# A change to a kernel

A Trainium2 kernel in raw Bass. Each change is traced through the code before it is run; then its result is given, and at the end why.

## The inputs

From the reference program:

~~~python
D_MODEL = 1024
BATCH = 1
SEQ = 256
DEPTH = 1
SB_HEADS = 8
SB_HEAD_DIM = 64
MLA_HEADS = 8
QK_NOPE_DIM = 64
QK_ROPE_DIM = 32
V_HEAD_DIM = 64
Q_LORA_RANK = 256
KV_LORA_RANK = 128
SB_WIDTH = SB_HEADS * SB_HEAD_DIM
MLA_WIDTH = MLA_HEADS * V_HEAD_DIM
D_MIX = SB_WIDTH + MLA_WIDTH
IN_COLS = 3 * SB_WIDTH + Q_LORA_RANK + KV_LORA_RANK + QK_ROPE_DIM
D_FF = 2816
CONV_WIDTH = 3
PLE_DIM = 256
Q_BLOCK = 128
ROPE_THETA = 10000.0
NORM_EPS = 1e-6
MAX_POS_OFFSET = 4096
CHUNK = 64
D_MIX_2 = D_MODEL
C_CONV = D_MIX_2 // 4
CONV_WIDTH_2 = 31
N_HEADS = 8
HEAD_DIM = 64
D_ATT = N_HEADS * HEAD_DIM
D_Q_LAT = 256
D_KV_LAT = 128
IDX_HEADS = 8
IDX_DIM = 64
TOPK_MAX = 256
C_POOL = D_MIX_2 // 4
POOL_WINDOWS = (2, 4, 8, 16)
POOL_GROUP = C_POOL // 4
N_GROUPS = 4
EXPERTS_PER_GROUP = 8
N_EXPERTS = N_GROUPS * EXPERTS_PER_GROUP
D_EXPERT = 512
MOE_BLOCK = 128
EPS = 1e-6
IN_SPLITS = (C_CONV, C_CONV, D_Q_LAT, D_KV_LAT, IDX_HEADS * IDX_DIM, IDX_DIM, IDX_HEADS, C_POOL)
def setup_inputs(seed=0):
    out = dict(first_inputs(seed))
    for name, value in second_inputs(seed + 1).items():
        if name != "x":
            out[name + "_2"] = value
    return out
def setup_inputs(seed=0):
    import zlib
    import numpy as np
    out = dict(_drawn_inputs(seed))
    spreads = {}
    factors = {'conv_b': 6.183,
     'g_ple_gate': 5.526,
     'b_ple_gate': 8.0,
     'norm1_g_2': 8.0,
     'conv_b_2': 52.749,
     'conv_ln_g_2': 8.0,
     'conv_ln_b_2': 50.986,
     'q_norm_g_2': 8.0,
     'kv_norm_g_2': 8.0,
     'w_uq_2': 3.159,
     'w_uk_2': 3.061,
     'pool_scale_2': 5.623,
     'norm2_g_2': 5.33,
     'router_g_b_2': 8.0,
     'router_e_b_2': 8.0}
    for name, (base, spread) in spreads.items():
        noise = np.random.default_rng([zlib.crc32(name.encode()), seed]).standard_normal(out[name].shape)
        drawn = base * np.exp(spread * noise) if base else spread * noise
        out[name] = __import__('jax').numpy.asarray(drawn.astype(out[name].dtype))
    for name, factor in factors.items():
        out[name] = (out[name] * factor).astype(out[name].dtype)
    return out
~~~

## The kernel

This version passes the check below. Parts that the changes do not touch are left out, as marked.

~~~python
import math
import itertools
import concourse.bass as bass
from concourse import mybir
from contextlib import ExitStack
import numpy as np
F32 = mybir.dt.float32
F32R = mybir.dt.float32r
I32 = mybir.dt.int32
ALU = mybir.AluOpType
ACT = mybir.ActivationFunctionType
AX = mybir.AxisListType
S = 256
# ... lines 14 to 56 left out
class Signal:
    def __init__(self, sem, step=1):
        self.sem, self.step, self.value, self.final, self.at = sem, step, 0, 0, {}
    def __getitem__(self, key):
        return (self.sem, self.at[key]) if key in self.at or Program.counted else None
class Issue:
    def __init__(self, ins):
        self.ins = ins
    def then_inc(self, signal, *key):
        signal.value += signal.step
        signal.at[key[0] if len(key) == 1 else key] = signal.value
# ... lines 68 to 90 left out
        return Issue(self.e and self.e.activation(o, i, ACT.Copy, scale=scale))
# ... lines 92 to 121 left out
def build(nc, A, out):
    with ExitStack() as ctx:
# ... lines 124 to 140 left out
        ar = sb("ar", [128, 17408])
# ... lines 142 to 156 left out
        pe_soft, act_soft, dve_soft, pool_soft = signals("soft")
# ... lines 158 to 163 left out
        pe_conv, act_conv, dve_conv, pool_conv = signals("conv")
        pe_out2, act_out2, dve_out2, pool_out2 = signals("out2")
# ... lines 166 to 169 left out
        landed = {n: Signal(sem(f"{n}_in"), 16) for n in (
            ["x0", "x2", "x4", "w0", "w1", "w2", "w4", "w6", "cols", "con", "rcount", "k4", "pos", "p", "brow", "crow"]
            + ["more3", "more6", "more7", "more8", "more9", "again17", "again18", "last0", "last1", "last2", "last3", "last4"])}
# ... lines 173 to 252 left out
        def conv_place(j, part_):
            o = 1024 * (j % 2) + 512 * part_
            return yT[:, o:o + 512]
        def up_bank(j, part_):
            return FB[(2 * j + part_) % 4]
        DOWN_ORDER = [(f, n) for f in range(20) for n in range(2)] + [(f, n) for n in range(2) for f in (20, 21)]
        def down_src(f, n):
            return slot("wdown", f // 4)[:, (f % 4) * 1024 + 512 * n:(f % 4) * 1024 + 512 * n + 512]
        pT, eT, brow = 0, 512, 2560
        GX, GW = (4096, 6144), [8192 + 1024 * k for k in range(6)] + [WP, WP + 1024]
        ZB = {(0, 0): 6, (1, 0): 7, (0, 1): 0, (1, 1): 1}
        def gate_part(n, k):
            return slot("wgate", n)[:, 512 * k:512 * k + 512], fr[:, GW[k]:GW[k] + 512], fr[:, GW[k] + 512:GW[k] + 1024]
        up, cacc, ctmp, qi, kiT, wiT = 0, 576, 1088, 1600, 2624, 2880
        cqn, ckvn, qu, qabs, vd, score = 3136, 3648, 3904, 4928, 6976, 8000
        rel, work, madd, p2, p4, p8, p16 = 8384, 9920, 10304, 10688, 11232, 11776, 12048
        pu, pmx, sA2, wT2, rwo, pwo = 12320, 12864, 13376, 14912, 16448, 16736
        UQ, UK, UV, RW = 0, 1024, 2048, 2560
        ut = misc[:, 128:256]
        upad = ar[:, up:up + 572].rearrange("p (c t) -> p c t", t=286)
        sig = ar[:, ctmp:ctmp + 512]
        acc = [ar[:, cacc + S * c:cacc + S * c + S] for c in range(2)]
        ki, wit, wi = ar[:, kiT:kiT + S], ar[64:72, wiT:wiT + S], misc[:, 80:96]
        sc, wk, ma = ar[:, score:score + 384], ar[:, work:work + 384], ar[:, madd:madd + 384]
        far = ar[0:64, score:score + 384].rearrange("p (c t) -> p c t", t=64)[:, 1:6:4, :]
        m8 = misc[:, 96:112]
        SPANS = ((0, 128, 0), (128, 384, 1))
        puv = ar[:, pu:pu + 544].rearrange("p (c t) -> p c t", t=272)
        mu, cvec = rb[:, 0, :], ar[:, cacc:cacc + 512]
        rw, pw = ar[:, rwo:rwo + 288], ar[:, pwo:pwo + 256]
        rw3 = rw.rearrange("p (k n) -> p k n", n=36)
        gc, gc1, sh = misc[:, 48:56], misc[:, 64:72], mod[:, 24:32]
        rwg = ar[:, ctmp:ctmp + 288]
        rbias = col("router_b", 0, 36)
        rwsh, rsum = ar[:, pwo + 256:pwo + 544], ar[:, pwo + 544:pwo + 580]
        LG, ST = 0, 1
        place = {k: (4 + k // 2, S * (k % 2)) for k in range(4)}
        place.update({4: (6, 0), 5: (2, 0), 6: (7, 0), 7: (3, 0)})
        sums = ar[:, 768:1024]
        TOKB = (2, 3, 4, 5)
        YB = (4, 5, 6, 7)
        HH, HL, HK = 12864, 8384, 15360
        def second_part(j, k):
            n, o = (512 if j < 2 else 72), 512 * k
            p = HK + 72 * k if j == 2 else 3584 + 512 * k if k < 5 else 6656 + 512 * (k - 5)
            return slot("win2", j)[:, o:o + n], fr[:, p:p + n], fr_slots[PLACE["win2", j]][:, o:o + n]
        def key_parts():
            src, lo = (x.rearrange("p (k n) -> p k n", n=512)[:, :, 0:72] for x in (slot("win2", 2), fr_slots[PLACE["win2", 2]][:, :]))
            return src, by(fr[:, HK:HK + 576], 72), lo
        def pview(o, c):
            return ar[:, o:o + 272 * c].rearrange("p (c t) -> p c t", t=272)
        lg = ar[:, 0:72].rearrange("p (j n) -> p j n", n=36)
        taken = [80]
        def alloc(n):
            o = ar[:, taken[0]:taken[0] + 2 * n].rearrange("p (j n) -> p j n", n=n)
            taken[0] += 2 * n
            return o
        gm, goh, gm2, gdiff = alloc(1), alloc(4), alloc(1), alloc(4)
        away, masked, top, few, left, M, key = alloc(4), alloc(32), alloc(8), alloc(8), alloc(32), alloc(32), alloc(32)
        share, gs, denom, G = alloc(32), alloc(1), alloc(1), left
        key2 = key.rearrange("p j n -> p (j n)")
        low, mxc = misc[:, 16:48], misc[:, 80:81]
        assert taken[0] <= 512
        rk = 1
        def bc(m, n):
            return m.broadcast_to([128, 2, n])
        def four(ap):
            return ap.rearrange("p j (g e) -> p j g e", e=8)
        def over_eight(ap):
            return ap.rearrange("p j (g o) -> p j g o", o=1).broadcast_to([128, 2, 4, 8])
        def fours(ap):
            return ap.rearrange("p (e o) -> p e o", o=1).broadcast_to([128, 4, 32])
        S_, SG = 512, 1024
        av, aT, ysb, st = 1536, 2048, 2560, 3584
        sl = aT
        W1, W2_ = bank(0), bank(1)
        FIRST_SLOTS = (0, 4, 1, 5, 2, 6, 3, 7)
        G2ROW, FROW = 5888, 6912
        rco = CON["rcount"][0]
        spare = [sq[:, 1024:2048], ar[:, 16384:17408], con[:, rco:rco + 512], rb.rearrange("p a t -> p (a t)"),
# ... lines 333 to 338 stand in the diff
        END = GROUPS - 1
        ntri_r, nones_r = fr_h[:, 0:128], fr_h[:, 128:256]
        def log_parts(i):
            o = (i % 2) * 768
            return pair(sB, i), fr[:, sA + o:sA + o + 768], fr[:, sB + o:sB + o + 768]
        def choice(base, g):
            o = base + 256 * (g % 2)
            return ar[:, o:o + 256].rearrange("p (j n) -> p j n", j=2)
        def choice_part(base, g, j):
            return choice(base, g)[:, j, :].rearrange("p (e c) -> p e c", c=32)
        def expert(j, lo, n):
            if j not in more:
                return slot("exps", j)[:, lo:lo + n]
            at = 0
            for m in more[j]:
                if at <= lo and lo + n <= at + m.shape[1]:
                    return m[:, lo - at:lo - at + n]
                at += m.shape[1]
        def expert_in(j):
            if j in more:
                return landed[f"again{j}" if j > 11 else f"more{j}"]["all"]
            return loaded("exps", j, int(j in (12, 13, 14)))
        END_PARTS = ((0, 256), (256, 256), (512, 128), (640, 128), (768, 128), (896, 64), (960, 64))
        END_SQUARES = ((0, 0, 256), (1, 256, 256), (3, 512, 256), (4, 768, 128), (6, 896, 128))
        def column_place(i, q, k):
            n = END_PARTS[i][1]
            return 4 * n * q + n * k
        def last_place(i):
            return PLACE["exps", 12 * END + (8, 9, 10, 10, 11, 11, 11)[i]] * SLOT + (0, 0, 0, 2048, 0, 2048, 3072)[i]
        def over_columns(c, q, k, m):
            if c < 2:
                return ((0, 128, column_place(c, q, k) + 128 * m),)
            if c == 2 or m == 0:
                return ((0, 128, 2048 * m + column_place(2, q, k)),)
            return ((0, 64, 2048 + column_place(5, q, k)), (64, 64, 3072 + column_place(6, q, k)))
        def tensor(pe):
            def column_sums(b, squares):
                n = len(squares)
                for k, (x, ready) in enumerate(squares):
                    q = 32 * (k % 4)
                    pe.wait_ge(ready)
                    t = pe.matmul(ps[q:q + 32, b, 0:S], ones[:, 0:32], x, k < 4, k >= n - 4)
                return t
            def idle_products(n, b):
                for _ in range(n):
                    pe.matmul(bank(b, 256, 384), ident, ident, True, True)
            def turned_over(b, r):
                for j in range(2):
                    t = pe.transpose(bank(b, 128 * j, 128 * j + 128), r[:, j:j + 1].broadcast_to([128, 128]), ident)
                return t
            def mod_half(j, kk, *free):
                mod_slot(j, *free, parts=(kk,))
            def mod_slot(j, *free, parts=(0, 1)):
                b = 4 if j > 7 else 5
                pe.wait_ge(loaded("modw", j), pool_mod["cond", j // 10], *free)
                for kk in parts:
                    k = 2 * (j % 4) + kk
                    for q in range(4):
                        t = pe.matmul(ps[32 * q:32 * q + 32, b, :], ar[:, cond + 32 * k:cond + 32 * k + 32],
                                      slot("modw", j)[:, 2048 * kk + 512 * q:2048 * kk + 512 * q + 512],
                                      (j, kk) in ((4, 0), (8, 0), (10, 0)), (j, kk) in ((7, 1), (9, 1), (11, 1)))
                if kk:
                    t.then_inc(pe_mod, "slot", j)
            def mod_total(s, *free):
                pe.wait_ge(dve_mod["sum", s], *free)
                for c in range(4):
                    t = pe.transpose(bank(5, 128 * c, 128 * c + 128), ar[:, modp + 128 * c:modp + 128 * c + 128], ident)
                t.then_inc(pe_mod, "total", s)
            def three_products(o, wh, wl, xh, xl, p, start, stop):
                pe_l, pe_r = (wl if p == 2 else wh), (xl if p == 1 else xh)
                return pe.matmul(o, pe_l, pe_r, start, stop)
            pe.wait_ge(dve_in["zeros"])
            for _ in range(5):
                pe.matmul(half(7, 0), yT[:, 0:128], yT[:, 0:256], True, True)
            for k in range(8):
                pe.wait_ge(landed[("w0", "w1", "w2", "w2", "w4", "w4", "w6", "w6")[k]]["all"], dve_in["h", k])
                for m in range(4):
                    t = pe.matmul(half(4 + m // 2, m % 2), ring[:, 512 * k + 128 * m:512 * k + 128 * m + 128], tile(hT, k),
                                  k == 0 and m % 2 == 0, k == 7)
                t.then_inc(pe_in, "q", k)
# ... lines 419 to 518 left out
            for i in range(2):
                pe.wait_ge(pool_stick["w", i], act_lat["v", 1])
                weighted(i, pair(wT, i), vS, 6).then_inc(pe_stick, "values", i)
# ... lines 522 to 533 left out
            for i in range(4):
# ... lines 535 to 538 left out
                if i == 1:
                    for p in range(2, 4):
                        pe.wait_ge(pool_stick["w", p], dve_lat["q_sin", 2], act_lat["qm", 2])
                        weighted(p, pair(wT, p), vS, 7).then_inc(pe_stick, "values", p)
# ... lines 543 to 546 left out
            def scores(kind, i, q, q2, k, k2, rows):
# ... lines 548 to 551 left out
                t.then_inc(pe_soft, kind, "scores", i)
            def mla_scores(i):
                pe.wait_ge(act_lat["qm", 3], dve_lat["qm", 3], act_lat["km", 3], pool_lat["kr"],
                           act_soft["mla", "turned", i - 2] if i > 1 else act_stick["w", 2 + i])
                scores("mla", i, lambda par: qm + S * (2 * i + par), 0, lambda par: km + S * (2 * i + par), 0, slice(0, 96))
            def dsa_scores(i):
                pe.wait_ge(act_conv["qa", i], dve_conv["ckv"], act_soft["dsa", "turned", i - 2] if i > 1 else dve_conv["dn"] if i else None)
                scores("dsa", i, lambda par: qabs + S * (2 * i + par), 0, lambda par: ckvn, 0, slice(0, 128))
            def turn(kind, i, sbuf):
# ... lines 561 to 566 left out
                t.then_inc(pe_soft, kind, "turn", i)
            def values(kind, i, pbuf, v, *ready):
                pe.wait_ge(act_soft[kind, "turned", i], *ready)
                weighted(i, pbuf, v, OB[i // 2]).then_inc(pe_soft, kind, "values", i)
# ... lines 571 to 585 left out
            values("mla", 0, mla_p[0], vm, dve_lat["vm", 1], dve_lat["qm", 3])
            values("mla", 1, mla_p[1], vm)
# ... lines 588 to 591 left out
            values("mla", 2, mla_p[0], vm, act_wo["root", 0])
            values("mla", 3, mla_p[1], vm)
# ... lines 594 to 767 left out
            for i in range(4):
# ... lines 769 to 774 left out
                t.then_inc(pe_in2, "scores", i)
            def column_root_sums(b, n, at):
                for j in range(2):
                    for k in range(n):
                        o = at + k * S + 128 * j
# ... lines 780 to 783 left out
            t.then_inc(pe_conv, "cq")
            projected(half(6, 0), 2, 512, 384).then_inc(pe_conv, "ckv")
            for j in range(2):
                pe.wait_ge(loaded("win2", 3))
                t = projected(half(7, j), 3, 256, 128 * j)
                if j == 0:
                    pe.wait_ge(act_conv["sq", 0], act_in2["wi"])
                    column_root_sums(5, 2, 0).then_inc(pe_conv, "norm", 0)
                    pe.wait_ge(act_conv["sq", 1])
                    column_root_sums(6, 1, 512).then_inc(pe_conv, "norm", 1)
            t.then_inc(pe_conv, "pool")
            pe.wait_ge(dve_conv["r", 0], act_conv["root", 0])
            turned_over(5, misc[:, 118:120]).then_inc(pe_conv, "over", 0)
            pe.wait_ge(dve_conv["r", 1], act_conv["root", 1])
            turned_over(6, misc[:, 122:124]).then_inc(pe_conv, "over", 1)
            pe.wait_ge(dve_conv["tap", 30, 1], act_in2["relu", 3])
            for k in range(2):
                t = pe.matmul(half(3, 0), ones, tile(ar, k, cacc), k == 0, k == 1)
            t.then_inc(pe_conv, "mu")
            for j in range(2):
                b = 4 if j == 0 else 6
                pe.wait_ge(loaded("wsm2", 0), act_conv["ckv"], dve_conv["ckv"] if j else None)
                for n in range(2):
                    for k in range(2):
                        pe.wait_ge(dve_conv["cq", k])
                        o = UQ + k * 512 + 256 * j + 128 * n
                        t = pe.matmul(half(b, n), slot("wsm2", 0)[:, o:o + 128], tile(ar, k, cqn), k == 0, k == 1)
                t.then_inc(pe_conv, "qu", j)
            pe.wait_ge(act_conv["dsq"], act_conv["mu"])
            column_root_sums(3, 2, 768).then_inc(pe_conv, "norm", 2)
            for i in range(4):
                b = (7, 5, 4, 6)[i]
                pe.wait_ge(act_conv["qu", i // 2], (act_conv["pool"], dve_conv["cq", 1], None, None)[i])
                for par in range(2):
                    h = 2 * i + par
                    t = pe.matmul(half(b, par), slot("wsm2", 0)[:, UK + 128 * h:UK + 128 * h + 128], tile(ar, i, qu), True, True)
                    t.then_inc(pe_conv, "qa", i, par)
            for j in range(2):
                pe.wait_ge(act_conv["qa", j], dve_conv["ckv"])
                pe.matmul(bank((7, 5)[j]), ar[:, ckvn + 128 * j:ckvn + 128 * j + 128], slot("wsm2", 0)[:, UV:UV + 512],
                          True, True).then_inc(pe_conv, "vd", j)
            pe.wait_ge(dve_conv["r", 2], act_conv["root", 2])
            turned_over(3, misc[:, 126:128]).then_inc(pe_conv, "over", 2)
            pe.wait_ge(dve_out2["rsum"], act_conv["qa", 3])
            pe.matmul(ps[:, 6, 0:36], ones, rsum, True, True).then_inc(pe_out2, "rbias")
# ... lines 829 to 841 left out
            pe.wait_ge(pool_conv["rw"], act_conv["vd", 0], pool_conv["pm"])
            for c in range(2):
                t = pe.matmul(half(7, c), pw[:, 128 * c:128 * c + 128], tile(ar, c, pmx), True, True)
                t.then_inc(pe_out2, "pool", c)
            pe.wait_ge(loaded("wout2", 0), act_conv["mix", 1], act_conv["qa", 2])
            mix_parts(0, (0, 1))
            pe.wait_ge(act_conv["vd", 1])
            mix_parts(1, (0, 1))
            turn("dsa", 0, dsa_s[0])
            pe.wait_ge(act_out2["pool", 0])
            mix_parts(0, (6,))
            dsa_scores(2)
            turn("dsa", 1, dsa_s[1])
            values("dsa", 0, dsa_p[0], vd, act_conv["vd", 1], dve_out2["rbias"])
            dsa_scores(3)
            pe.wait_ge(act_out2["pool", 1])
            mix_parts(0, (7,))
            values("dsa", 1, dsa_p[1], vd)
            mix_parts(1, (6, 7))
            turn("dsa", 2, dsa_s[0])
            pe.wait_ge(act_out2["at", 0])
            mix_parts(0, (2, 3))
            values("dsa", 2, dsa_p[0], vd, act_out2["pool", 1])
            turn("dsa", 3, dsa_s[1])
            mix_parts(1, (2, 3))
            values("dsa", 3, dsa_p[1], vd)
# ... lines 868 to 870 left out
            def wout2_tile(k, ks):
# ... lines 872 to 874 left out
                t.then_inc(pe_out2, "tile", k)
            def tile_logits(k):
                pe.wait_ge(dve_out2["x", k])
                for j in range(2):
                    o = k * S + 128 * j
                    t = pe.matmul(ps[:, LG, 36 * j:36 * j + 36], xT[:, o:o + 128], rwg[:, 36 * k:36 * k + 36], k == 0 and j == 0, k == 7)
                t.then_inc(pe_out2, "logits", k)
            pe.wait_ge(act_out2["at", 1])
            for k in range(4):
                wout2_tile(k, (4, 5))
            pe.wait_ge(pool_conv["rwg"])
# ... lines 886 to 906 left out
            pe.wait_ge(dve_out2["squares"])
# ... lines 908 to 1048 left out
        def scalar(act):
# ... lines 1050 to 1089 left out
            def stick_exp(i):
                act.wait_ge(pe_stick["sums", i], pe_stick["values", i - 2] if i > 1 else None)
                act.activation(as2(pair(wT, i)), two(2 * (i % 2)), ACT.Exp).then_inc(act_stick, "w", i)
            def stick_out(p):
                act.wait_ge(pe_stick["values", 2 * p + 1])
# ... lines 1095 to 1156 left out
            def turned(kind, i, p):
                act.wait_ge(pe_soft[kind, "turn", i], pe_soft[kind, "values", i - 2] if i > 1 else None)
                act.copy(as2(p), two(2 * (i % 2))).then_inc(act_soft, kind, "turned", i)
            def out_rounded(n, k):
                src, hi, _ = wo_part(n, k)
                act.wait_ge(loaded("wo", n), pe_soft["mla", "scores", 3])
# ... lines 1163 to 1169 left out
            def mla_out(p):
                o = oT[:, 1024 + 512 * p:1536 + 512 * p]
                act.wait_ge(pe_soft["mla", "values", 2 * p + 1])
# ... lines 1173 to 1365 left out
            def rectified(i):
                act.wait_ge(pe_in2["scores", i], dve_in2["weighed", i - 2] if i > 1 else None)
# ... lines 1368 to 1370 left out
            act.wait_ge(pe_conv["cq"])
# ... lines 1372 to 1374 left out
            act.wait_ge(pe_conv["ckv"])
# ... lines 1376 to 1380 left out
            for i, (b, dim, c) in enumerate(((5, 256, 116), (6, 128, 120))):
                act.wait_ge(pe_conv["norm", i])
                row_root(misc[:, c:c + 2], ps[:, b, 0:2], dim).then_inc(act_conv, "root", i)
            act.wait_ge(pe_conv["pool"], pool_conv["zero"])
            act.copy(puv[:, :, 16:272], by(bank(7), S)).then_inc(act_conv, "pool")
            act.wait_ge(pe_conv["mu"])
            act.copy(mu, half(3, 0), 1.0 / 256).then_inc(act_conv, "mu")
            act.wait_ge(pool_conv["d"])
            act.activation(sq[:, 768:1280], cvec, ACT.Square).then_inc(act_conv, "dsq")
            for j in range(2):
                act.wait_ge(pe_conv["qu", j])
                act.copy(ar[:, qu + 512 * j:qu + 512 * j + 512], bank(4 + 2 * j)).then_inc(act_conv, "qu", j)
            act.wait_ge(pe_conv["norm", 2])
            row_root(misc[:, 124:126], ps[:, 3, 0:2], 256).then_inc(act_conv, "root", 2)
            for i in range(4):
                act.wait_ge(pe_conv["qa", i, 1])
                act.copy(ar[:, qabs + 512 * i:qabs + 512 * i + 512], bank((7, 5, 4, 6)[i])).then_inc(act_conv, "qa", i)
            for j in range(2):
                act.wait_ge(pe_conv["vd", j])
                act.copy(ar[:, vd + 512 * j:vd + 512 * j + 512], bank((7, 5)[j])).then_inc(act_conv, "vd", j)
            act.wait_ge(dve_conv["dn"], dve_conv["cq", 1])
# ... lines 1402 to 1404 left out
            def dsa_out(p):
                act.wait_ge(pe_soft["dsa", "values", 2 * p + 1], dve_conv["ckv"])
                act.copy(yT[:, 512 + 512 * p:1024 + 512 * p], bank(OB[p])).then_inc(act_out2, "at", p)
            shares("dsa", 0, dsa_s[0], 0.125)
            act.wait_ge(pe_out2["pool", 1])
            for c in range(2):
                act.copy(tile(yT, 6 + c), half(7, c), col("pool_scale", c)).then_inc(act_out2, "pool", c)
            shares("dsa", 1, dsa_s[1], 0.125)
            turned("dsa", 0, dsa_p[0])
            turned("dsa", 1, dsa_p[1])
            shares("dsa", 2, dsa_s[0], 0.125)
            dsa_out(0)
            shares("dsa", 3, dsa_s[1], 0.125)
            turned("dsa", 2, dsa_p[0])
            turned("dsa", 3, dsa_p[1])
            dsa_out(1)
            act.tables("sqrt_and_others")
            for k in range(8):
                act.wait_ge(dve_out2["x", k], pool_out2["squares", k - 4] if k > 4 else None)
                act.activation(tile(sq, k % 4) if k else sums, tile(xT, k), ACT.Square).then_inc(act_out2, "xsq", k)
            act.wait_ge(pe_route["cols"])
            row_root(misc[:, 112:114], ps[:, ST, S:S + 2], 1024).then_inc(act_route, "root")
            act.wait_ge(dve_route["rh"], pe_out2["logits", 7])
# ... lines 1428 to 1445 left out
            act.wait_ge(dve_conv["gc"])
# ... lines 1447 to 1473 left out
        def vector(dve):
# ... lines 1475 to 1587 left out
            def maxima(kind, i, s, mask, scale):
                m, s2 = small[:, (i % 2) * 16:(i % 2) * 16 + 16], as2(s)
                dve.wait_ge(pe_soft[kind, "scores", i], pe_soft[kind, "turn", i - 2] if i > 1 else None)
# ... lines 1591 to 1718 left out
            def conv_tap(j, p, d):
                for i in range(2):
                    f = 2 * j + i + 22 * p
                    y, u = conv_place(j, p)[:, S * i:S * i + S], half(up_bank(j, p), i)
                    dve.wait_ge(act_up["base", j, p, 1] if d == 1 else dve_up["tap", j, p, i])
                    dve.scalar_tensor_tensor(y[:, d:S], u[:, 0:S - d], col("conv_w", 44 * (2 - d) + f), y[:, d:S], ALU.mult, ALU.add).then_inc(
                        dve_up, *(("tap", j, p, i) if d == 1 else ("conv", j, p)))
# ... lines 1726 to 1800 left out
            dve.wait_ge(pool_conv["ut"])
            dve.scalar_tensor_tensor(ut, ident, -1000.0, ut, ALU.mult, ALU.add).then_inc(dve_conv, "ut")
# ... lines 1803 to 1823 left out
            dve.wait_ge(act_in2["gate"], pool_conv["pad"])
            t = dve.tensor_tensor(upad[:, :, 30:286], by(bank(0), S), by(sig, S), ALU.mult).then_inc(dve_in2, "glu")
            dve.wait_ge(t)
            for c in range(2):
                dve.tensor_scalar(acc[c], upad[:, c, 0:S], col("conv_k2", 31 * c), col("conv_b2", c), ALU.mult, ALU.add).then_inc(
                    dve_conv, "tap", 0, c)
            for k in range(1, 31):
                for c in range(2):
                    dve.wait_ge(dve_conv["tap", k - 1, c])
                    dve.scalar_tensor_tensor(acc[c], upad[:, c, k:k + S], col("conv_k2", 31 * c + k), acc[c], ALU.mult, ALU.add).then_inc(
                        dve_conv, "tap", k, c)
# ... lines 1835 to 1861 left out
            for i, c in enumerate((116, 120)):
                dve.wait_ge(act_conv["root", i])
                dve.reciprocal(misc[:, c + 2:c + 4], misc[:, c:c + 2]).then_inc(dve_conv, "r", i)
            top_rounds(2)
            dve.wait_ge(pe_conv["over", 0], act_conv["cq"])
            for k in range(2):
                dve.scalar_tensor_tensor(tile(ar, k, cqn), tile(yT, k), col("q_norm", k), half(5, 0), ALU.mult, ALU.mult).then_inc(dve_conv, "cq", k)
            dve.wait_ge(pe_conv["over", 1], act_conv["ckv"])
            dve.scalar_tensor_tensor(ar[:, ckvn:ckvn + S], yT[:, 512:768], col("kv_norm"), half(6, 0), ALU.mult, ALU.mult).then_inc(dve_conv, "ckv")
# ... lines 1871 to 1873 left out
            dve.wait_ge(pool_conv["rwsh"])
            dve.reduce(rsum, rwsh.rearrange("p (k n) -> p n k", n=36), ALU.add).then_inc(dve_out2, "rsum")
            dve.wait_ge(act_conv["root", 2])
            dve.reciprocal(misc[:, 126:128], misc[:, 124:126]).then_inc(dve_conv, "r", 2)
            dve.wait_ge(pe_conv["over", 2], pool_conv["d"])
            dve.tensor_tensor(by(cvec, S), by(cvec, S), wide(half(3, 0), 2), ALU.mult).then_inc(dve_conv, "dn")
            dve.scalar_tensor_tensor(gc, mod[:, 32:40], 1.0, col("norm2_g", 0, 8), ALU.add, ALU.mult).then_inc(dve_conv, "gc")
            dve.wait_ge(pe_out2["rbias"])
            dve.tensor_tensor(rbias, ps[:, 6, 0:36], col("router_b", 0, 36), ALU.add).then_inc(dve_out2, "rbias")
            dsa_s, dsa_mask = [pair(sA2, i) for i in range(2)], ma.rearrange("p (o n) -> p o n", o=1).broadcast_to([128, 2, 384])
            dve.wait_ge(dve_in2["mask"])
            for i in range(2):
                maxima("dsa", i, dsa_s[i], dsa_mask, 0.125)
            for i in range(2):
                shares("dsa", i, dsa_s[i])
            for i in range(2, 4):
                maxima("dsa", i, dsa_s[i % 2], dsa_mask, 0.125)
            for i in range(2, 4):
                shares("dsa", i, dsa_s[i % 2])
            for k in range(8):
                b, o = place[k]
                dve.wait_ge(pe_out2["tile", k | 1 if k < 4 else k])
                dve.scalar_tensor_tensor(tile(xT, k), bank(b, o, o + S), mod[:, 16 + k:17 + k], tile(xT, k), ALU.mult, ALU.add).then_inc(dve_out2, "x", k)
            dve.wait_ge(pool_out2["squares", 6], act_out2["xsq", 7])
            dve.tensor_tensor(sums, sums, tile(sq, 3), ALU.add).then_inc(dve_out2, "squares")
# ... lines 1899 to 1901 left out
            dve.wait_ge(pe_out2["logits", 7], dve_route["rh"], pool_conv["pm"], pool_conv["rwg"])
            for j in range(2):
                t = dve.scalar_tensor_tensor(lg[:, j, :], ps[:, LG, 36 * j:36 * j + 36], r_h[:, j:j + 1], rbias, ALU.mult, ALU.add).then_inc(
# ... lines 1905 to 2009 left out
        def gpsimd(pool):
# ... lines 2011 to 2065 left out
            t = pool.tensor_tensor(ut, ones, ntri, ALU.add).then_inc(pool_conv, "ut")
            t = pool.memset(upad[:, :, 0:30], 0.0).then_inc(pool_conv, "pad")
            pool.wait_ge(t)
            t = pool.memset(by(ar[:, p2:pu + 544], 272)[:, :, 0:16], 0.0).then_inc(pool_conv, "zero")
            w = slot("wsm2", 0)
            pool.wait_ge(t, loaded("wsm2", 0))
            t = pool.tensor_copy(rw, w[:, RW:RW + 288]).then_inc(pool_conv, "rw_copy")
            pool.wait_ge(t)
            t = pool.tensor_copy(pw, w[:, RW + 288:RW + 544]).then_inc(pool_conv, "rw")
            pool.wait_ge(t, dve_mod["mod", 2])
            t = pool.tensor_tensor(rwsh.rearrange("p (k n) -> p k n", n=36), rw3,
                                   sh.rearrange("p (k o) -> p k o", o=1).broadcast_to([128, 8, 36]), ALU.mult).then_inc(pool_conv, "rwsh")
            pool.wait_ge(t, act_conv["mu"])
            t = pool.tensor_tensor(by(cvec, S), by(cvec, S), wide(mu, 2), ALU.subtract).then_inc(pool_conv, "d")
            pool.wait_ge(t, act_conv["pool"])
            t = pool.tensor_tensor(pview(p2, 2)[:, :, 16:272], puv[:, :, 16:272], puv[:, :, 15:271], ALU.add).then_inc(pool_conv, "p2")
            pool.wait_ge(t)
            t = pool.tensor_tensor(pview(p4, 2)[:, :, 16:272], pview(p2, 2)[:, :, 16:272], pview(p2, 2)[:, :, 14:270],
                                   ALU.add).then_inc(pool_conv, "p4")
            q4, q8 = pview(p4, 2)[:, 1:2, :], pview(p8, 1)
            pool.wait_ge(t)
            t = pool.tensor_tensor(q8[:, :, 16:272], q4[:, :, 16:272], q4[:, :, 12:268], ALU.add).then_inc(pool_conv, "p8")
            pool.wait_ge(t)
            t = pool.tensor_tensor(pview(p16, 1)[:, :, 16:272], q8[:, :, 16:272], q8[:, :, 8:264], ALU.add).then_inc(pool_conv, "p16")
            for lo, src, c in ((0, p2, 0), (64, p4, 0), (0, p8, 1), (64, p16, 1)):
                o = CON["rcount"][0] + S * c
                pool.wait_ge(t, landed["rcount"]["all"])
                t = pool.tensor_tensor(ar[lo:lo + 64, pmx + S * c:pmx + S * c + S], ar[lo:lo + 64, src + 16:src + 272],
                                       con[lo:lo + 64, o:o + S], ALU.mult).then_inc(pool_conv, "mean", c)
            pmv = by(ar[:, pmx:pmx + 512], S)
            pool.wait_ge(t)
            t = pool.tensor_tensor(pmv, pmv, puv[:, :, 16:272], ALU.subtract).then_inc(pool_conv, "pm")
            pool.wait_ge(t, dve_conv["gc"], dve_in2["glu"])
            t = pool.tensor_tensor(rwg.rearrange("p (k n) -> p k n", n=36), rw3,
                                   gc.rearrange("p (k o) -> p k o", o=1).broadcast_to([128, 8, 36]), ALU.mult).then_inc(pool_conv, "rwg")
            for k in range(1, 7):
                pool.wait_ge(t, act_out2["xsq", k], act_out2["xsq", 0])
                t = pool.tensor_tensor(sums, sums, tile(sq, k % 4), ALU.add).then_inc(pool_out2, "squares", k)
            for g in range(GROUPS):
                for j in range(2):
                    pool.wait_ge(t, dve_route["G"], dve_exp["chosen", g, 1], pe_exp["st", g - 2] if g > 1 else None)
                    t = pool.tensor_tensor(choice_part(SG, g, j), choice_part(S_, g, j), fours(G[:, j, 4 * g:4 * g + 4]),
                                           ALU.mult).then_inc(pool_exp, "weighed", g, j)
        def used(name, j, half=1):
            if name == "exps":
                return (pe_exp["slot", j, half] if j % 12 < 8 else pe_exp["slot", j],)
            if name == "wup":
                return (pe_up[j, 7],)
            if name == "wdown":
                return (pe_down[4 * j + 3, 1] if j < 5 else pe_down[21, 1, 1],)
            if name == "modw":
                return (dve_mod["column", 4 * j + 3] if j < 4 else pe_mod["slot", j],)
            return {
                ("win", 1): (pe_in["k", 7, 2],), ("win", 3): (pe_lat["lat", 7],), ("win", 2): (pe_lat["v7", 1],), ("wqkv", 0): (pe_lat["vm", 1],),
                ("wo", 0): (dve_wo["lo", 0, 7], pool_wo["lo", 0, 5]), ("wo", 1): (dve_wo["lo", 1, 6], pool_wo["lo", 1, 7]),
                ("wple", 0): (pe_gate["e", 1, 1],), ("wgate", 0): (pool_gate["lo", 0, 7],),
                ("wgate", 1): (dve_gate["lo", 1, 6], pool_gate["lo", 1, 7]), ("win2", 0): (pe_in2["glu"],), ("win2", 1): (pe_in2["qi", 1],),
                ("win2", 2): (pe_conv["ckv"],), ("win2", 3): (pe_conv["pool"],), ("wsm2", 0): (pe_conv["vd", 1], pool_conv["rw"]),
                ("wout2", 0): (pe_out2["tile", 3],), ("wout2", 1): (pe_out2["tile", 7],)}[name, j]
        def sync(sp):
            for n, o, i in (("x0", xg[:, 0:520], A["xg"][:, 0:520]),
                            ("w0", ring[:, 0:512], A["win"][0][:, 0:512]), ("w1", ring[:, 512:1024], A["win"][0][:, 512:1024]),
                            ("x2", xg[:, 520:1032], A["xg"][:, 520:1032]), ("w2", ring[:, 1024:2048], A["win"][0][:, 1024:2048]),
                            ("x4", xg[:, 1032:2056], A["xg"][:, 1032:2056]), ("w4", ring[:, 2048:3072], A["win"][0][:, 2048:3072]),
                            ("w6", ring[:, 3072:4096], A["win"][0][:, 3072:4096]), ("cols", cols[:, :], A["cols"]),
                            ("con", con[:, 0:rco], A["con"][:, 0:rco]), ("pos", pos_i, A["pos"])):
                sp.dma_start(o, i).then_inc(landed[n], "all")
            def ring_load(name, j):
                n = {("win", 3): 3584, ("wqkv", 0): 3072, ("wdown", 5): 2048, ("wple", 0): 2048, ("win2", 3): 2048,
                     ("wsm2", 0): 3104}.get((name, j), SLOT)
                if name == "exps" and j in (12, 13, 14):
                    for h in range(2):
                        sp.wait_ge(*used(*BEFORE[name, j], h))
                        sp.dma_start(slot(name, j)[:, 2048 * h:2048 * h + 2048],
                                     expert_rows(j)[:, 2048 * h:2048 * h + 2048]).then_inc(ring_in[PLACE[name, j]], name, j, h)
                    return
                if name == "exps" and j in RUNS:
                    for i in range(j, j + RUNS[j]):
                        sp.wait_ge(*used(*BEFORE[name, i]))
                    o = PLACE[name, j] * SLOT
                    sp.dma_start(ring[:, o:o + RUNS[j] * SLOT], expert_run(j)).then_inc(ring_in[PLACE[name, j]], name, j, 0)
                    return
                if name == "exps":
                    sp.wait_ge(*(used(*BEFORE[name, j])))
                    sp.dma_start(slot(name, j), expert_rows(j)).then_inc(ring_in[PLACE[name, j]], name, j, 0)
                    return
                if (name, j) == ("modw", 5):
                    sp.wait_ge(pe_in["q", 7])
                elif (name, j) in BEFORE:
                    sp.wait_ge(*used(*BEFORE[name, j]))
                if (name, j) == ("win", 1):
                    n = 2048
                    sp.dma_start(slot(name, j)[:, 0:n], A[name][j][:, 0:n]).then_inc(ring_in[PLACE[name, j]], name, j, 0)
                    sp.dma_start(slot(name, j)[:, n:SLOT], A[name][j][:, n:SLOT]).then_inc(landed["k4"], "all")
                    return
                sp.dma_start(slot(name, j)[:, 0:n], A[name][j][:, 0:n]).then_inc(ring_in[PLACE[name, j]], name, j, 0)
            def more_load(j, name, *free, places=(0, 8)):
                lo = 0
                sp.wait_ge(*free)
                for i, o in enumerate(more[j]):
                    n = o.shape[1]
                    if places[0] <= i < places[1]:
                        sp.dma_start(o, expert_rows(j)[:, lo:lo + n]).then_inc(landed[name], "all")
                    lo += n
            for name, j in STREAM[:-2]:
                if name == "exps" and RUN_OF[j] < j:
                    continue
                if (name, j) == ("wple", 0):
                    sp.wait_ge(pe_up[10, 7])
                    sp.dma_start(ar[:, pT:pT + 512], A["pT"]).then_inc(landed["p"], "all")
                    sp.dma_start(ar[:, brow:brow + 1024], A["brow"]).then_inc(landed["brow"], "all")
                ring_load(name, j)
                if (name, j) == ("wqkv", 0):
                    sp.dma_start(con[:, rco:rco + 512], A["con"][:, rco:rco + 512]).then_inc(landed["rcount"], "all")
                if (name, j) == ("wup", 2):
                    sp.wait_ge(pe_joint["mix", "sums"])
                    sp.dma_start(sq[:, 0:1024], A["crow"]).then_inc(landed["crow"], "all")
                if (name, j) == ("exps", 5):
# ... lines 2184 to 2194 stand in the diff
            j = 12 * END + 10
            sp.wait_ge(*used(*BEFORE["exps", j]))
            for i, lo, n in ((2, 0, 2048), (3, 2048, 2048), (4, 4096, 2048), (5, 6144, 1024), (6, 7168, 1024)):
                if i == 4:
                    j = 12 * END + 11
                    sp.wait_ge(*used(*BEFORE["exps", j]))
                o, lo = last_place(i), lo % SLOT
                sp.dma_start(ring[:, o:o + n], expert_rows(j)[:, lo:lo + n]).then_inc(landed[f"last{i - 2}"], "all")
            for j in range(2):
                sp.wait_ge(act_end["out", j], dve_end["out", j])
                sp.dma_start(out[:, 1024 * j:1024 * j + 1024], sq[:, 1024 * j:1024 * j + 1024]).then_inc(stored, "out", j)
        gT, grow, gbc, oa, osl, kept = 1024, 1536, 2048, 2560, 4608, 7936
        gTt = ar[0:32, gT:gT + S]
        def over_row(ex):
            o = grow + S * (ex % 2)
            return ar[0:32, o:o + S]
        def over_wide(ex):
            o = gbc + S * (ex % 2)
            return ar[:, o:o + S]
        def over_act_tile(ex, m):
            o = oa + 1024 * (ex % 2) + S * m
            return ar[:, o:o + S]
        def over_x(n, c):
            o = S * (4 * (n % 2) + c) + 128 * (n // 2)
            return hT[:, o:o + 128]
        def over_sync(sp):
            for ex in range(NE):
                for s in range(12):
                    n = 12 * ex + s
                    sp.wait_ge(over_pe[("slot",) + divmod(n - RING, 12)] if n >= RING else None)
                    o = SLOT * (n % RING)
                    sp.dma_start(ring[:, o:o + SLOT], expert_rows(12 * (ex // 4) + s)).then_inc(over_in[n % RING], ex, s)
            for j in range(2):
                sp.wait_ge(over_dve["out", j, 0], over_dve["out", j, 1])
                sp.dma_start(out[:, 1024 * j:1024 * j + 1024], sq[:, 1024 * j:1024 * j + 1024]).then_inc(over_stored, "all")
        def over_tensor(pe):
            pe.wait_ge(over_dve["G"])
            for j in range(2):
                t = pe.transpose(ps[0:32, 0, 128 * j:128 * j + 128], G[:, j, :], ident)
            t.then_inc(over_pe, "gT")
            pe.wait_ge(over_act["gT"])
            for n in range(4):
                for c in range(4):
                    t = pe.transpose(ps[:, n, 128 * c:128 * c + 128], yT[:, 512 * n + 128 * c:512 * n + 128 * c + 128], ident)
                t.then_inc(over_pe, "y", n)
            for ex in range(NE):
                q = ex % 4
                pe.wait_ge(over_dve["row", ex], over_act["x", 3], over_dve["act", ex - 1, 3] if ex else None)
                pe.matmul(bank(3, 0, S), ones[0:32, :], over_row(ex), True, True).then_inc(over_pe, "wide", ex)
                for s in range(8):
                    b, i = 2 * (s // 4), (12 * ex + s) % RING
                    pe.wait_ge(over_in[i][ex, s], over_act["wide", ex], over_act["silu", ex - 1, 3] if ex else None)
                    for m in range(4):
                        for kk in range(2):
                            k, o = 2 * (s % 4) + kk, i * SLOT + 2048 * kk + 512 * q + 128 * m
                            t = pe.matmul(half(b + m // 2, m % 2), ring[:, o:o + 128], tile(hT, k), k == 0 and m % 2 == 0, k == 7)
                    t.then_inc(over_pe, "slot", ex, s)
                for c in range(4):
                    i = (12 * ex + 8 + c) % RING
                    pe.wait_ge(over_in[i][ex, 8 + c], over_act["kept", 3])
                    for m in range(8):
                        if ex < NE - 4:
                            k, mo, places = c, m, ((0, 128, 1024 * q + 128 * m),)
                        else:
                            k, mo, places = m // 2, 2 * c + m % 2, over_columns(c, q, m // 2, m % 2)
                        pe.wait_ge(over_dve["act", ex, k])
                        for f, n, o in places:
                            o += i * SLOT
                            t = pe.matmul(half(YB[mo // 2], mo % 2)[f:f + n, :], ring[:, o:o + n], over_act_tile(ex, k),
                                          ex == 0 and k == 0 and mo % 2 == 0, ex == NE - 1 and k == 3)
                    t.then_inc(over_pe, "slot", ex, 8 + c)
            pe.wait_ge(over_dve["gain"], over_act["kept", 3])
            for j in range(2):
                for n in range(2):
                    b, o = YB[2 * j + n], kept + 1024 * j + 512 * n
                    pe.matmul(bank(b), ident, ar[:, o:o + 512], True, False)
                    for c in range(4):
                        o = (4 * n + c) * S + 128 * j
                        t = pe.matmul(bank(b, 128 * c, 128 * c + 128), xT[:, o:o + 128], ident, False, True)
                    t.then_inc(over_pe, "sum", j, n)
# ... lines 2275 to 2325 left out
        engines = ((tensor, over_tensor), (scalar, over_scalar), (vector, over_vector), (gpsimd, None), (sync, over_sync))
# ... lines 2327 to 2349 left out
        for x in stages + overs + ring_in + list(landed.values()) + [stored]:
# ... lines 2351 to 2389 left out
def lay_out(I):
# ... lines 2391 to 2478 left out
    for n in sorted(set(RUNS.values())):
# ... lines 2480 to 2495 left out
~~~

## The check

Each version is built for the chip and then run in the instruction-level simulator with its race detector on. The run must end, and the outputs must be finite and agree with the reference within bounds. A version can fail by a data race, a semaphore race, a deadlock, NaN or inf, wrong values, a read of memory that it has not written, or a refusal by the build. The simulator fills memory that was never written with NaN and refuses most reads of bytes that still belong to an earlier tile.

## Change 1, to the kernel above

~~~diff
--- before.py
+++ after.py
@@ -333,6 +333,7 @@
                  sd.rearrange("p a t -> p (a t)"), ar[:, 3584:4096]]
         more = {3: [hT[:, :], ar[:, 1536:3584]], 6: spare}
         more.update({7 + i: [ar[:, 4096 + SLOT * i:4096 + SLOT * (i + 1)]] for i in range(3)})
+        more[7] = [ar[:, 4096:6656], ar[:, 6656:8192]]
         more[8] = [ar[:, 8192:10240], ar[:, 10752:12288], ar[:, 10240:10752]]
         more.update({17: more[8], 18: more[9]})
         part8, whole = misc[:, 16:32], misc[:, 32:38]
@@ -2184,11 +2185,12 @@
                     more_load(3, "more3", pe_conv["qu", 1], dve_in2["glu"])
                 elif (name, j) == ("exps", 2):
                     more_load(8, "more8", dve_in2["mask"], pool_conv["pm"], places=(0, 2))
-                    more_load(7, "more7", pe_out2["pool", 1], pe_out2["rbias"], pe_soft["dsa", "values", 3], act_out2["at", 0], act_out2["at", 1],
-                              dve_conv["tap", 30, 1], pool_conv["pm"], pool_conv["rwg"], dve_out2["rbias"], act_out2["pool", 1])
+                    more_load(6, "more6", pe_out2["pool", 1], pe_out2["rbias"], pe_conv["vd", 1], dve_conv["tap", 30, 1], pool_conv["pm"],
+                              pool_conv["rwg"], dve_out2["rbias"])
+                    more_load(7, "more7", pe_soft["dsa", "scores", 3], places=(0, 1))
+                    more_load(7, "more7", pe_soft["dsa", "values", 3], act_out2["at", 0], act_out2["at", 1], act_out2["pool", 1], places=(1, 2))
                     more_load(8, "more8", places=(2, 3))
-                    for i in (9, 6):
-                        more_load(i, f"more{i}")
+                    more_load(9, "more9")
                 elif (name, j) == ("exps", 16):
                     for i in (17, 18):
                         more_load(i, f"again{i}", *used("exps", i - 9))
~~~

### Trace

1. The diff by hunk.
   - `more[7]` becomes two views, `ar[:, 4096:6656]` and `ar[:, 6656:8192]`.
   - After `exps` 2, `more6` moves ahead of `more7` with a shorter wait list that contains no `pe_soft` value.
   - `more7` part 0 waits on `pe_soft["dsa","scores",3]`. Part 1 waits on `values` 3, both `at`, and `pool` 1.
   - The third part of `more8` and all of `more9` follow. The semaphore objects keep their names.

2. Sizes of `more[7]`: 2560 + 1536 = 4096 = SLOT. In `more_load`, `lo` still advances when a part is skipped, so part 1 reads columns 2560 to 4096. Can `expert(7, lo, n)` straddle 2560 and return None? Gate and up tiles sit at 2048*kk + 512*q + 128*m, and 2560 = 2048 + 512 is a tile edge. `more[8]` was already cut at 2048 and 3584. The cut closes.

3. Waits on `landed["more7"]` and `landed["more6"]`: `expert_in` uses `["all"]`, and `signal.at` keeps the last value. Two DMAs give 32 for `more7`, and a reader waits for that full total. `more6` has one increment per view, as before. No partial value is awaited, so early increments do no harm.

4. `more7` part 0 covers `ar` 4096:6656. Former users are `qu` (3904:4928) and `qabs` (4928:6976). `qu` is last read by the `qa` products, which `act_conv["qa",3]` follows. `qabs` i=3 spans 6464:6976 and is read by `dsa_scores(3)`. The Trainium skill's TensorE page says that MATMULs complete in program order, so `scores` 3 also covers scores 0 to 2. Part 0 closes.

5. `more7` part 1 covers 6656:8192: the tail of `qabs`, `vd` (6976:8000), and the start of `score` (8000:8384). `values("dsa", 3, dsa_p[1], vd)` is the last read of `vd`, and its increment is awaited. `score` is covered by `dve_in2["mask"]`, already waited on by SP before `more8`. Part 1 closes.

6. The third part of `more8` covers 10240:10752, which holds `madd` (10304:10688), read by `maxima("dsa", 3, ...)`. SP waits on `values` 3 first. Those values need `turned` 3, the turn, and the shares of the maxima. It closes, as does `more9` after the same wait.

7. `more6` writes `spare`: `sq` 1024:2048, `ar` 16384:17408, the `rcount` part of `con`, `rb`, `sd`, and `ar[:, 3584:4096]`. By part:
   - `sq` 1024:1280 holds the squares at 768:1280, read by `column_root_sums(3, 2, 768)`. `pe_conv["vd",1]` comes later on PE, so this closes.
   - `rcount` and `mu` in `rb` are read by Pool before `pm`; this closes.
   - `rw`, `pw`, `rwsh`, `rsum` at 16448:17316 are covered by `rwg`, `pool` 1 and `rbias`.
   - The remaining users of `sd` are in omitted lines.

8. `ar[:, 3584:4096]` holds the end of `cqn` (3136:3648), `ckvn` (3648:3904), and the start of `qu`. Who still reads `ckvn`? `dsa_scores` passes `lambda par: ckvn` as the key operand for every i. PE order is: both `pe_out2["pool"]` increments, `mix_parts`, `turn("dsa",0,...)`, `dsa_scores(2)`, `turn` 1, `values` 0, `dsa_scores(3)`. Do the new waits imply that scores 2 or 3 finished?
   - `pe_out2["pool",1]`, `pe_out2["rbias"]` and `pe_conv["vd",1]` are all issued before `dsa_scores(2)`.
   - `dve_out2["rbias"]` and `dve_conv["tap",30,1]` precede the DSA maxima on VectorE.
   - `pm` and `rwg` depend on `gc`, `glu` and pool work, not on `pe_soft`.
   
   None covers them. After these waits, SP can write expert weights over 3648:3904 while `dsa_scores(2)` or `(3)` is still to read it.

9. A second overlap: `wT2` is 14912 and `rwo` is 16448, a space of 1536, or two pairs of 768. If `dsa_p[1]` is the upper pair it ends at 16448 and meets 16384:17408, with `turned` 3 and `values` 3 still to come. Its definition is omitted, so step 8 carries the finding.

10. Could an earlier SP wait hide this? `ring_load` for `exps` 2 waits on the prior tenant of its slot, and `BEFORE` is omitted. `more8` just after it names `mask` and `pm`, and `more7` names `values` 3, events that would be implied if the stream already stood behind `wout2`. The printed waits thus suggest that SP arrives earlier.

11. No wait cycle appears: the events awaited need nothing from these loads. The split and the new `more7` waits are sound. The fault is the advanced `more6`, whose DMA into `ar` 3584:4096 is unordered with the PE reads of `ckvn` in DSA scores 2 and 3, likely joined by the `wT2` overlap. Wrong scores could follow, but the race detector should report the unordered accesses first. The forecast is a data race.

Verdict before the run: it fails with a data race (chance of passing: 4 in 100).

### Result

The version failed with a data race.

~~~text
RaceCondition: Single-core race (core 0)
READ(ar) without proper synchronization with prior op WRITE(ar) that updates more6_in to 96, but this READ only waited on more6_in >= 0. The prior op is SDMA packets on HWDGE queue of SP (qSPDynamicHW) engines 0,1,2,3,4,5,6,7,8,9,10,11,12,13,14,15 (#75 on engine 0).
Prior Instruction I-184 :  SP DMACopy out=[dt.float32@ar_set+3584:[[17408, 128], [1, 512]]] in=[dt.float32@in_exps_set+3149312:[[4096, 128], [1, 512]]] queue=qSPDynamicHW mode=Copy oob_is_err=True cce_op=AluOpType.bypass single_packet=False ant_dge_precooked=True  update:S[more6_in]+=16
Current Instruction I-4086 :  PE Matmult wait:S[act_soft]>=29 out=[dt.float32@ps_set:[[4096, 128], [1, 128]]] in=[dt.float32@ar_set+3648:[[17408, 128], [1, 128]], dt.float32@ar_set+5952:[[17408, 128], [1, 128]]] start_tensor_calc=True stop_tensor_calc=True tile_size=(128, 128) tile_position=(0, 0) 
~~~

## Trying a fix

Step 8 found this: the sixth `more6` increment, 96, belongs to `ar` 3584:4096, and the matmul reads `ckvn` at 3648 with `qabs` at 5952, so `dsa_scores(2)`. That view needs `scores` 3. By step 9, `ar` 16384:17408 likely needs `values` 3.

~~~diff
--- before.py
+++ after.py
@@ -2187,7 +2187,10 @@
                     more_load(8, "more8", dve_in2["mask"], pool_conv["pm"], places=(0, 2))
                     more_load(6, "more6", pe_out2["pool", 1], pe_out2["rbias"], pe_conv["vd", 1], dve_conv["tap", 30, 1], pool_conv["pm"],
-                              pool_conv["rwg"], dve_out2["rbias"])
+                              pool_conv["rwg"], dve_out2["rbias"], places=(0, 1))
+                    more_load(6, "more6", places=(2, 5))
                     more_load(7, "more7", pe_soft["dsa", "scores", 3], places=(0, 1))
+                    more_load(6, "more6", places=(5, 6))
                     more_load(7, "more7", pe_soft["dsa", "values", 3], act_out2["at", 0], act_out2["at", 1], act_out2["pool", 1], places=(1, 2))
+                    more_load(6, "more6", places=(1, 2))
                     more_load(8, "more8", places=(2, 3))
                     more_load(9, "more9")
~~~

The `ckvn` view now follows `scores` 3, and the view from 16384 follows `values` 3, the last read of `dsa_p[1]`. Six DMAs still bring `more6` to 96, each keeping its source columns, and no awaited event needs these loads. The four early views keep the change's purpose. The main risk is an omitted reader of `sd` or `rb` between the early waits and `values` 3, which the first race could have hidden. Chance of passing: 83 in 100.

The patched version passed the check.

The run bears out the cure for the reported `ckvn` race; the patched version was not run on a chip. No run tested `places=(1, 2)` alone, and its need rests on the left-out definition of `dsa_p`. The patch keeps four of the six `more6` views at the early point. The `ckvn` view now waits for `scores` 3, still ahead of the wait on `values` 3, and only the view from 16384 goes back behind `values` 3. The risk that the forecast named for `sd` and `rb` did not show.

## Why change 1 failed

The rule comes from the code: SP must wait for the last reader, or for an event that implies it has finished, before it issues the overwriting DMA, because in this kernel only semaphores order the two. Before the change, the wait on `pe_soft["dsa", "values", 3]` stood on SP ahead of all of `more6` and protected `ar` 3584:4096. A chip could overwrite the keys in the same way and give wrong scores (not run).

The trace in hindsight. The forecast before the first run was right, and step 8 decided it; the message confirms it for scores 2. Step 9 rested on the omitted definition of `dsa_p`: that race is likely but not named by the message, and the patched version rules it out by issuing `places=(1, 2)` after the wait on `values` 3. Step 7 left the users of `sd` open; the patched version issues that view at the early point and passes, so no fault shows there in the simulator. Step 10 left open whether an earlier SP wait covered the read; the result settles that none did.

To carry over. When a load scattered over several spare regions is moved ahead of another load, list for each region its last use, read or write, and check that the waits still in front of the load imply that this use has finished. Waits that belonged to the load it used to follow no longer protect it.
